# A change to a kernel

A Trainium2 kernel in raw Bass. Each change is traced through the code before it is run; then its result is given, and at the end why.

## The inputs

From the reference program:

~~~python
D_MODEL = 1024
BATCH = 1
SEQ = 512
DEPTH = 2
DEC_BATCH = 8
DEC_SEQ = 1
PAST_LEN = 4096
PAGE_SIZE = 128
N_AB = (DEPTH + 1) // 2
N_C = DEPTH // 2
EPS = 1e-6
D_A = D_MODEL // 2
CONV_W = 31
H_B = 4
D_BV = D_MODEL // 2
D_BK = D_BV // 2
DK_B = D_BK // H_B
DV_B = D_BV // H_B
GATE_RANK = 16
GATE_TAU = 16.0
GLA_CHUNK = 64
D_IN_AB = 2 * D_A + 2 * D_BK + 2 * D_BV + GATE_RANK
H_C = 16
D_NOPE = 64
D_ROPE = 32
D_V = 64
R_Q = 384
R_KV = 256
D_IN_C = R_Q + R_KV + D_ROPE
ROPE_BASE = 10000.0
MLA_SCALE = (D_NOPE + D_ROPE) ** -0.5
Q_BLOCK = 128
H_P = 8
N_KEYS = 128
N_EXPERTS = N_KEYS * N_KEYS
D_KEY = 256
D_HALF = D_KEY // 2
TOPK = 16
PEER_BLOCK = 128
kernel_name = 'hybrid_conv_gla_mla_peer_step'
~~~

The reference program's inputs, by name, type and shape:

~~~text
x_prompt: float32 [1, 512, 1024]
x_sample: float32 [8, 1, 1024]
cache_ckv: float32 [1, 320, 128, 256]
cache_kpe: float32 [1, 320, 128, 32]
state_conv: float32 [1, 8, 30, 512]
state_gla: float32 [1, 8, 4, 64, 128]
page_table: int32 [8, 32]
ab_norm: float32 [1, 1024]
ab_w_in: float32 [1, 1024, 2576]
conv_w: float32 [1, 31, 512]
conv_b: float32 [1, 512]
conv_ln_g: float32 [1, 512]
conv_ln_b: float32 [1, 512]
gla_w_gate: float32 [1, 16, 256]
gla_b_gate: float32 [1, 256]
gla_head_g: float32 [1, 128]
ab_w_out: float32 [1, 1024, 1024]
c_norm: float32 [1, 1024]
c_w_in: float32 [1, 1024, 672]
c_q_norm: float32 [1, 384]
c_kv_norm: float32 [1, 256]
c_w_q_b: float32 [1, 384, 1536]
c_w_uk: float32 [1, 256, 16, 64]
c_w_uv: float32 [1, 256, 16, 64]
c_w_out: float32 [1, 1024, 1024]
ffn_norm: float32 [2, 1024]
peer_w_q: float32 [2, 1024, 2048]
peer_keys: float32 [2, 8, 2, 128, 128]
peer_u: float32 [2, 16384, 1024]
peer_v: float32 [2, 16384, 1024]
final_norm: float32 [1024]
~~~

## The kernel

This version passes the check below. Parts that the changes do not touch are left out, as marked.

~~~python
from contextlib import ExitStack
import numpy as np
import concourse.bass as bass
from concourse import mybir
F32 = mybir.dt.float32
I32 = mybir.dt.int32
U32 = mybir.dt.uint32
ALU = mybir.AluOpType
ACT = mybir.ActivationFunctionType
AX = mybir.AxisListType
D_MODEL, SEQ, DEC_BATCH, PAST_LEN, PAGE = 1024, 512, 8, 4096, 128
EPS = 1e-6
D_A, CONV_W, H_B, D_BV, D_BK, DK_B, DV_B, GATE_RANK = 512, 31, 4, 512, 256, 64, 128, 16
GATE_TAU = 16.0
D_IN_AB = 2 * D_A + 2 * D_BK + 2 * D_BV + GATE_RANK
H_C, D_NOPE, D_ROPE, D_V, R_Q, R_KV = 16, 64, 32, 64, 384, 256
D_IN_C = R_Q + R_KV + D_ROPE
ROPE_BASE = 10000.0
MLA_SCALE = (D_NOPE + D_ROPE) ** -0.5
H_P, N_KEYS, D_KEY, D_HALF, TOPK = 8, 128, 256, 128, 16
# ... lines 21 to 23 left out
NT = SEQ // 128
# ... lines 25 to 39 left out
    def sem(name):
        made.append(nc.alloc_semaphore(prefix + name))
        return made[-1]
# ... lines 43 to 56 left out
def even_layer(nc, w, out, ident, x_sb):
    with ExitStack() as ctx:
        def sb(name, shape, dt=F32):
            return ctx.enter_context(nc.sbuf_tensor("a_" + name, shape, dt))
        sem = signals(nc, ctx, "a_")
# ... lines 62 to 90 left out
        own_seq = sb("own_seq", [DEC_BATCH, DEC_BATCH])
# ... lines 92 to 94 left out
        xs = scratch[:, 0:2 * D_MODEL].rearrange("p (b n) -> p b n", b=2)
# ... lines 96 to 124 left out
        def pair(t, rows=128):
            return t[0:rows, :].rearrange("p (b n) -> p b n", b=2)[:, :, 0:half]
        def halves(ap):
            return ap.rearrange("p (b n) -> p b n", b=2)
        def by_head(t, c, h):
            at = 512 * (h % 2) + 256 * (c % 2) + 128 * (h // 2)
            return ps[t][:, at:at + 128]
# ... lines 132 to 161 left out
        def _(sp):
            for (lo, hi), arrived in zip(W_IN_COLS, w_in_in):
                for k in range(KC):
                    sp.dma_start(w_in[:, k, lo:hi], w["ab_w_in"][0, 128 * k:128 * k + 128, lo:hi]).then_inc(arrived, 16)
            sp.dma_start(masks[:], w["level_masks"]).then_inc(masks_in, 16)
            sp.wait_ge(row_ps, NT + 1)
            sp.dma_start(w_out, w["ab_w_out"][0].rearrange("(k p) n -> p k n", p=128)).then_inc(w_out_in, 16)
# ... lines 169 to 171 left out
            sp.dma_start(out["new_conv_sample"][0, :, 0:PAD - 1, :], w["state_conv"][0, :, 1:PAD, :]).then_inc(stores, 16)
# ... lines 173 to 200 left out
        def _(act):
            act.dma_start(norm_col[:], w["ab_norm_cols"]).then_inc(small_in, 16)
            act.dma_start(conv_wc[:], w["conv_w_cols"]).then_inc(small_in, 16)
            act.dma_start(chan[:], w["chan_cols"]).then_inc(small_in, 16)
            act.dma_start(w_gate[:], w["gla_w_gate"][0]).then_inc(small_in, 16)
            act.dma_start(gate_b[:], w["gate_b_cols"]).then_inc(small_in, 16)
            act.dma_start(head_gain[:], w["gla_head_g"].to_broadcast([128, DV_B])).then_inc(small_in, 16)
            act.dma_start(own_seq[:], w["own_seq"]).then_inc(small_in, 16)
            act.dma_start(st_conv[:], w["state_conv_cols"]).then_inc(state_in, 16)
# ... lines 210 to 212 left out
            def channel_out(j):
# ... lines 214 to 219 left out
                elif j in (K0, K1):
                    ins = nc.scalar.copy(halves(kT[:, j - K0, :]), pair(src))
                elif j in (Q0, Q1):
# ... lines 223 to 264 left out
            for g in range(2):
                act.dma_start(s_smp[:, g], w["state_gla"][0, :, 2 * g:2 * g + 2].rearrange("b h k v -> (h k) b v")).then_inc(state_in, 16)
# ... lines 267 to 297 left out
        def _(dve):
# ... lines 299 to 304 left out
            for t in range(NT + 1):
                n = rows_of(t)
                nc.vector.tensor_tensor_reduce(u[0:n, 2 * (t % 2):2 * (t % 2) + 2, PAD:PAD + 512], x_sb[0:n, t, :].rearrange("p (a b) -> p a b", a=2),
                                               x_sb[0:n, t, :].rearrange("p (a b) -> p a b", a=2), 1.0 / D_MODEL, 0.0,
# ... lines 309 to 414 left out
            for c in range(NT):
# ... lines 416 to 418 left out
                for g in range(2):
                    for h in range(2):
                        rows = slice(64 * h, 64 * h + 64)
                        src = kv_bank(c)[rows, 256 * g + 128 * h:256 * g + 128 * h + 128]
                        if c == 0:
                            last = nc.vector.tensor_copy(state[rows, 1, g, :], src)
                        else:
                            last = nc.vector.scalar_tensor_tensor(out=state[rows, c + 1, g, :], in0=state[rows, c, g, :], scalar=bend[rows, g, c:c + 1],
# ... lines 427 to 447 left out
            def v_block(h):
                if h >= 2:
                    dve.wait_ge(skv_ps, h - 1)
                nc.vector.tensor_tensor(vblk[:, h % 2], bc(v[0:DEC_BATCH, NT, DV_B * h:DV_B * h + DV_B].unsqueeze(1), [DEC_BATCH, DEC_BATCH, DV_B]),
                                        bc(own_seq[:].unsqueeze(2), [DEC_BATCH, DEC_BATCH, DV_B]), ALU.mult).then_inc(vblk_ready, 1)
            v_block(0)
            v_block(1)
            for h in range(H_B):
                rows = slice(64 * (h % 2), 64 * (h % 2) + 64)
                dve.wait_ge(skv_ps, h + 1)
                dve.wait_ge(s_decayed, 2)
                nc.vector.tensor_tensor(s_smp[rows, h // 2], s_smp[rows, h // 2], ps[0][rows, :].rearrange("p (b v) -> p b v", b=DEC_BATCH), ALU.add).then_inc(skv_used, 1)
                if h + 2 < H_B:
                    v_block(h + 2)
            for h in range(H_B):
                dve.wait_ge(so_ps, h + 1)
                step(nc.vector.tensor_tensor(vblk[:, 0], ps[3][0:DEC_BATCH, :].rearrange("p (b v) -> p b v", b=DEC_BATCH),
                                             bc(own_seq[:].unsqueeze(2), [DEC_BATCH, DEC_BATCH, DV_B]), ALU.mult))
# ... lines 466 to 473 left out
        def _(pe):
            for t in range(NT + 1):
# ... lines 476 to 479 left out
                for k in range(KC):
                    last = nc.tensor.transpose(ps[2 + t % 2][:, 128 * k:128 * k + n], xs[0:n, t % 2, 128 * k:128 * k + 128], ident[0:n, 0:n])
                last.then_inc(xT_ps, 1)
            pe.wait_ge(xT_ready, NT + 1)
            def channel_job(j):
# ... lines 485 to 489 left out
                rows = GATE_RANK if j == GLOW else 128
                if j in (L0, L1):
                    pe.wait_ge(job_act, evacuated(GLOW)[1])
                for b in range(2):
                    dst = ps[j % 2][0:rows, 512 * b:512 * b + half]
# ... lines 495 to 497 left out
                    for k in range(KC):
                        last = nc.tensor.matmul(dst, w_in[:, k, JOB_COLS[j]:JOB_COLS[j] + rows], xT[:, k, half * b:half * b + half],
# ... lines 500 to 535 left out
            def last_rows():
                pe.wait_ge(xc_ready, 1)
                for c in range(4):
                    nc.tensor.transpose(ps[2][0:PAD, 128 * c:128 * c + 128], u[:, c, SEQ:SEQ + PAD], ident[:])
                    last = nc.tensor.transpose(ps[2][0:DEC_BATCH, 512 + 128 * c:512 + 128 * c + 128], u[:, c, PAD + SEQ:PAD + TOK], ident[:])
                last.then_inc(tail_ps, 1)
            for l in range(LEVELS + 1):
# ... lines 543 to 548 left out
                for cp in range(2):
# ... lines 550 to 552 left out
                    for c in (2 * cp, 2 * cp + 1):
                        for h in range(H_B):
                            rows = slice(64 * (h % 2), 64 * (h % 2) + 64)
                            last = nc.tensor.matmul(by_head(i % 2, c, h), k_[rows, h // 2, 128 * c:128 * c + 128],
                                                    q_[rows, h // 2, 128 * c:128 * c + 128], start=True, stop=True)
# ... lines 558 to 565 left out
            for c in range(NT):
                for g in range(2):
                    last = nc.tensor.transpose(ps[2][:, 256 * c + 128 * g:256 * c + 128 * g + 128], kD[:, g, 128 * c:128 * c + 128], ident[:])
            last.then_inc(kdt_ps, 1)
            pe.wait_ge(kdt_ready, 1)
            for g in range(2):
                last = nc.tensor.transpose(ps[2][0:DEC_BATCH, 128 * g:128 * g + 128], kT[:, g, SEQ:TOK], ident[:])
# ... lines 573 to 578 left out
            def b_transposed(t):
# ... lines 580 to 585 left out
                for c in range(4):
                    last = nc.tensor.transpose(ps[2][:, n * c:n * c + n], b_rows[0:n, t % 2, 128 * c:128 * c + 128], ident[0:n, 0:n])
                last.then_inc(bT_ps, 1)
            for t in range(NT):
# ... lines 590 to 593 left out
                for h in range(H_B):
                    rows = slice(64 * (h % 2), 64 * (h % 2) + 64)
                    dst = by_head(1 + 2 * (t % 2), 0, h)
                    last = nc.tensor.matmul(dst, attn[:, t // 2, h % 2, t % 2, 128 * (h // 2):128 * (h // 2) + 128], v[:, t, 128 * h:128 * h + 128], start=True, stop=(t == 0))
                    if t:
                        last = nc.tensor.matmul(dst, qB[rows, h // 2, 128 * t:128 * t + 128], state[rows, t, h // 2, :], start=False, stop=True)
# ... lines 600 to 605 left out
            for h in range(H_B):
                rows = slice(64 * (h % 2), 64 * (h % 2) + 64)
# ... lines 608 to 610 left out
                for b in range(2):
                    last = nc.tensor.matmul(ps[0][rows, 512 * b:512 * b + 512], k_rows[:, 64 * h:64 * h + 64],
# ... lines 613 to 615 left out
            for h in range(H_B):
                rows = slice(64 * (h % 2), 64 * (h % 2) + 64)
                if h:
                    pe.wait_ge(so_used, h)
                for b in range(2):
                    last = nc.tensor.matmul(ps[3][0:DEC_BATCH, 512 * b:512 * b + 512], qT[rows, h // 2, SEQ:TOK],
                                            s_smp[rows, h // 2, 4 * b:4 * b + 4, :].rearrange("p b v -> p (b v)"), start=True, stop=True)
# ... lines 623 to 636 left out
RING = 8
GROUP = 2
GROUPS = TOPK // GROUP
NEG = -3.0e38
def peer_layer(nc, w, layer, ident, x_sb):
    with ExitStack() as ctx:
        def sb(name, shape, dt=F32):
            return ctx.enter_context(nc.sbuf_tensor(f"p{layer}_{name}", shape, dt))
        def psum(name, shape):
            return ctx.enter_context(nc.psum_tensor(f"p{layer}_{name}", shape, F32))
        sem = signals(nc, ctx, f"p{layer}_")
        rows = sb("rows", [128, RING, 2 * D_MODEL])
        w_q = sb("w_q", [128, KC, H_P * D_KEY])
        keysT = sb("keysT", [128, 2 * H_P * N_KEYS])
        gain = sb("gain", [128, D_MODEL])
        zero = sb("zero", [128, 128])
        eps = sb("eps", [128, 1])
        iota16 = sb("iota16", [128, TOPK])
        spread = sb("spread", [DEC_BATCH, 128])
        gatherT = sb("gatherT", [128, DEC_BATCH])
        own_k = sb("own_k", [128, TOPK])
        x_cur = sb("x_cur", [128, D_MODEL])
        x_next = sb("x_next", [128, D_MODEL])
        xT = sb("xT", [128, KC, 128])
        xT_first = sb("xT_first", [128, KC, 128])
        sq = sb("sq", [128, D_MODEL])
# ... lines 663 to 687 left out
        ids_lo = sb("ids_lo", [128, TOPK // 2], U32)
        ids_hi = sb("ids_hi", [128, TOPK // 2], U32)
        gate = sb("gate", [128, TOPK])
        dots = sb("dots", [128, 4, GROUP])
        acts = sb("acts", [128, 4, GROUP])
        diag = sb("diag", [128, 4, GROUP, 128])
        acc = psum("acc", [128, D_MODEL])
        turn = psum("turn", [128, D_MODEL])
        q_bank = psum("q_bank", [128, 512])
        s_bank = psum("s_bank", [128, 512])
        loaded, w_q_first, w_q_in, zeroed = sem("loaded"), sem("w_q_first"), sem("w_q_in"), sem("zeroed")
        sq_ready, root_ready, xn_ready, xT_ps, xT_ready, xcur_ready = (sem("sq_ready"), sem("root_ready"), sem("xn_ready"), sem("xT_ps"), sem("xT_ready"), sem("xcur_ready"))
        q_ps, q_ready, s_ps, s_ready, routed, rel_ready, ex_ready = (sem("q_ps"), sem("q_ready"), sem("s_ps"), sem("s_ready"), sem("routed"), sem("rel_ready"), sem("ex_ready"))
        qT_ps, qT_ready, looked = sem("qT_ps"), sem("qT_ready"), sem("looked")
        rt, inv_ready, gates_ready, gate_copied = sem("rt"), sem("inv_ready"), sem("gates_ready"), sem("gate_copied")
# ... lines 703 to 712 stand in the diff
            sp.dma_start(gain[:], w["ffn_norm"][layer:layer + 1, :].to_broadcast([128, D_MODEL])).then_inc(loaded, 16)
            sp.dma_start(iota16[:], w["iota16"]).then_inc(loaded, 16)
            sp.dma_start(spread[:], w["spread"]).then_inc(loaded, 16)
            sp.dma_start(gatherT[:], w["gatherT"]).then_inc(loaded, 16)
            sp.dma_start(own_k[:], w["own_k"]).then_inc(loaded, 16)
            sp.dma_start(keysT[:], w["keysT"][layer]).then_inc(loaded, 16)
            for heads, arrived in (((0, 1), w_q_first), ((1, H_P), w_q_in)):
                cols = slice(D_KEY * heads[0], D_KEY * heads[1])
                for k in range(KC):
                    sp.dma_start(w_q[:, k, cols], w["peer_w_q"][layer, 128 * k:128 * k + 128, cols]).then_inc(arrived, 16)
        @block.gpsimd
# ... lines 724 to 754 stand in the diff
                n = rows_of(t) if isinstance(t, int) else 128
                if not first:
                    act.wait_ge(xn_ready, t)
                    act.sem_inc(paced_act, 1)
                nc.scalar.activation(sq[0:n, :], x_sb[0:n, t, :] if isinstance(t, int) else x_sb[:, bass.ds(t, 1), :].rearrange("p a n -> p (a n)"),
                                     ACT.Square, scale=D_MODEL ** -0.5, accum_out=rstd[0:n, :]).then_inc(sq_ready, 1)
                act.wait_ge(sq_ready, t + 1)
                nc.scalar.activation(rstd[0:n, :], rstd[0:n, :], ACT.Sqrt, bias=eps[0:n, :]).then_inc(root_ready, 1)
# ... lines 763 to 778 left out
            def gelu(i, g):
                act.wait_ge(dotted, i + 1)
                nc.scalar.activation(acts[:, g % 4, :], dots[:, g % 4, :], ACT.Gelu).then_inc(gelud, 1)
            def first_window(h):
                a, b = 2 * h + 1, 2 * h + 2
                i = h * GROUPS
# ... lines 785 to 795 left out
                for g in range(5, GROUPS):
                    gelu(i + g, g)
                exps(b, 128)
            def window(t, h, n, opens=False):
                m = (t + 1) * H_P + h
                i = (t * H_P + h) * GROUPS
# ... lines 802 to 813 left out
                for g in range(3, GROUPS - 1):
                    gelu(i + g, g)
                exps(m, n)
                gelu(i + GROUPS - 1, GROUPS - 1)
# ... lines 818 to 836 left out
            for g in range(H_P // GROUP):
                gelu(NT * H_P * GROUPS + g, g)
        @block.vector
        def _(dve):
            def after(sem_, value):
                dve.wait_ge(sem_, value)
                dve.sem_inc(paced_dve, 1)
            def prepare(t, inverses, first=False):
                n = rows_of(t) if isinstance(t, int) else 128
# ... lines 846 to 850 left out
                nc.vector.scalar_tensor_tensor(out=x_next[0:n, :], in0=x_sb[0:n, t, :] if isinstance(t, int) else x_sb[:, bass.ds(t, 1), :].rearrange("p a n -> p (a n)"),
                                               scalar=rstd[0:n, :], in1=gain[0:n, :], op0=ALU.mult, op1=ALU.mult).then_inc(xn_ready, 1)
            def route(r, m, n, h, inverses):
# ... lines 854 to 889 left out
                def lookup():
# ... lines 891 to 896 left out
                    nc.vector.tensor_tensor(hit[0:n].rearrange("p c k j -> p (c k) j"), bc(splitf[0:n].rearrange("p c k -> p (c k)").unsqueeze(2), [n, 2 * TOPK, TOPK]),
                                            bc(iota16[0:n, :].unsqueeze(1), [n, 2 * TOPK, TOPK]), ALU.is_equal).then_inc(looked, 1)
# ... lines 899 to 903 left out
                    if n == 128:
                        dst = ids[:, bass.ds(m * TOPK, TOPK)] if not isinstance(m, int) else ids[:, m * TOPK:m * TOPK + TOPK]
                    else:
                        dst = smp[0:n, 0, bass.ds(h * TOPK, TOPK)]
                    nc.vector.scalar_tensor_tensor(out=dst, in0=sel[0:n, 0, :], scalar=float(N_KEYS), in1=sel[0:n, 1, :], op0=ALU.mult, op1=ALU.add).then_inc(routed, 1)
                def softmax():
# ... lines 910 to 912 left out
                    if n == 128:
                        dst = gates[:, bass.ds(m * TOPK, TOPK)] if not isinstance(m, int) else gates[:, m * TOPK:m * TOPK + TOPK]
                    else:
                        dst = smp[0:n, 1, bass.ds(h * TOPK, TOPK)]
                    nc.vector.tensor_scalar(dst, ex[0:n, :], ex_inv[0:n, :], None, ALU.mult).then_inc(gates_ready, 1)
                return [first8, next8, pairs, lookup], softmax
            def dot(n, g, table=TOPK // RING):
                for j in range(GROUP):
                    k = g * GROUP + j
                    dve.wait_ge(rows_in[k % RING], (n * table + k // RING + 1) * 16)
                    last = nc.vector.tensor_tensor_reduce(rows[:, k % RING, 0:D_MODEL], rows[:, k % RING, 0:D_MODEL], x_cur[:], 1.0, 0.0,
                                                          ALU.mult, ALU.add, dots[:, g % 4, j:j + 1])
# ... lines 925 to 936 stand in the diff
                nc.vector.tensor_copy(dst[:], src).then_inc(sem_, 1)
            def take_gate(n, made):
                dve.wait_ge(gates_ready, made)
                after(diag_ready, n * GROUPS + 1)
                src = gates[:, n * TOPK:n * TOPK + TOPK] if isinstance(n, int) else gates[:, bass.ds(n * TOPK, TOPK)]
                nc.vector.tensor_copy(gate[:], src).then_inc(gate_copied, 1)
                dve.wait_ge(gate_copied, n + 1)
            def first_window(h):
# ... lines 945 to 948 left out
                for g in range(GROUPS):
                    dot(h, g)
                    if g == 0:
                        copy_ids(ids_hi, h, 8, hi_ready)
                    else:
                        weigh(h * GROUPS + g - 1, g - 1)
                    if 1 <= g < 5:
                        parts_a[g - 1]()
                    if g == 4:
                        dve.wait_ge(routed, b)
                        copy_ids(ids_lo, h + 1, 0, lo_ready)
# ... lines 960 to 963 left out
                weigh(h * GROUPS + GROUPS - 1, GROUPS - 1)
                softmax_b()
            def window(t, h, rows_next, last_head=False, made=None):
                n = t * H_P + h
                m = n + H_P
                parts, softmax = route(m, m, rows_next, h, (t + 1) * (H_P + 1) + h + 2)
                take_gate(n, n + 1 if made is None else made)
                for g in range(GROUPS):
# ... lines 972 to 978 stand in the diff
                        weigh(n * GROUPS + g - 1, g - 1)
                    if 3 <= g < 7:
                        parts[g - 3]()
                softmax()
                weigh(n * GROUPS + GROUPS - 1, GROUPS - 1)
            def next_x(t):
                dve.wait_ge(dotted, t * H_P * GROUPS)
                nc.vector.tensor_copy(x_cur[:], x_next[:]).then_inc(xcur_ready, 1)
                dve.wait_ge(xcur_ready, t + 1)
            def add_to_x(t):
                n = rows_of(t) if isinstance(t, int) else 128
                xt = x_sb[0:n, t, :] if isinstance(t, int) else x_sb[:, bass.ds(t, 1), :].rearrange("p a n -> p (a n)")
                dve.wait_ge(acc_ready, t + 1)
# ... lines 992 to 997 stand in the diff
            nc.vector.tensor_copy(x_cur[:], x_next[:]).then_inc(xcur_ready, 1)
            parts, softmax = route(0, 0, 128, 0, 2)
            for part in parts:
                part()
            dve.wait_ge(routed, 1)
            copy_ids(ids_lo, 0, 0, lo_ready)
            softmax()
            prepare(1, 3)
# ... lines 1006 to 1014 left out
                next_x(t + 1)
                add_to_x(t)
            prepare(NT, NT * (H_P + 1) + 1)
            with dve.Fori(0, H_P - 1) as h:
                window(NT - 1, h, DEC_BATCH)
            window(NT - 1, H_P - 1, DEC_BATCH, last_head=True)
            dve.wait_ge(spread_ps, 1)
            nc.vector.tensor_tensor(smp_hit[:], q_bank[:, 0:256].rearrange("p (a k) -> p a k", k=TOPK), bc(own_k[:].unsqueeze(1), [128, 2 * H_P, TOPK]), ALU.mult).then_inc(smp_step, 1)
# ... lines 1023 to 1028 stand in the diff
            dve.wait_ge(dotted, NT * H_P * GROUPS)
            nc.vector.tensor_copy(x_cur[:], turn[:, :]).then_inc(xcur_ready, 1)
            add_to_x(NT - 1)
            dve.wait_ge(xcur_ready, NT + 1)
            dve.wait_ge(gate_copied, NT * H_P + 1)
            for g in range(H_P // GROUP):
                dot(NT * H_P, g)
                if g:
                    weigh(NT * H_P * GROUPS + g - 1, g - 1, wide=False)
            weigh(NT * H_P * GROUPS + 3, 3, wide=False)
            add_to_x(NT)
        @block.tensor
        def _(pe):
            def transpose_x(t):
                n = rows_of(t) if isinstance(t, int) else 128
                pe.wait_ge(xn_ready, t + 1)
                for k in range(KC):
                    last = nc.tensor.transpose(turn[:, 128 * k:128 * k + n], x_next[0:n, 128 * k:128 * k + 128], ident[0:n, 0:n])
                last.then_inc(xT_ps, 1)
                pe.wait_ge(xT_ready, t + 1)
            def queries(m, h, n, first=False, src=xT):
                if not first:
                    pe.wait_ge(qT_ready, m)
                for k in range(KC):
                    cols = w_q[:, k, bass.ds(h * D_KEY, D_KEY)]
                    last = nc.tensor.matmul(q_bank[0:n, 0:D_KEY], src[:, k, 0:n], cols, start=(k == 0), stop=(k == KC - 1))
                last.then_inc(q_ps, 1)
            def transpose_q(m, n):
                pe.wait_ge(q_ready, m + 1)
                pe.sem_inc(paced_pe, 1)
                for c in range(2):
                    last = nc.tensor.transpose(q_bank[:, 256 + 128 * c:256 + 128 * c + n], q_rows[0:n, 128 * c:128 * c + 128], ident[0:n, 0:n])
                last.then_inc(qT_ps, 1)
            def scores(m, h, n, first=False):
# ... lines 1063 to 1065 left out
                for c in range(2):
                    last = nc.tensor.matmul(s_bank[0:n, 128 * c:128 * c + 128], qT[:, c, 0:n], keysT[:, bass.ds((2 * h + c) * N_KEYS, N_KEYS)], start=True, stop=True)
                last.then_inc(s_ps, 1)
            def open_acc(t, n):
                pe.wait_ge(acc_used, t + 1)
                for b in range(2):
                    nc.tensor.matmul(acc[0:n, 512 * b:512 * b + 512], zero[:, 0:n], keysT[:, 0:512], start=True, stop=False)
            def close_acc(n):
                for b in range(2):
                    last = nc.tensor.matmul(acc[0:n, 512 * b:512 * b + 512], zero[:, 0:n], keysT[:, 0:512], start=False, stop=True)
                last.then_inc(acc_ready, 1)
            def experts(i, g, n):
# ... lines 1078 to 1083 stand in the diff
                    last.then_inc(rows_used, 1)
            def first_window(h):
                a, b = 2 * h + 1, 2 * h + 2
                i = h * GROUPS
                queries(a, h + 1, 128, src=xT_first)
                transpose_q(a, 128)
                scores(a, h + 1, 128)
                experts(i, 0, 128)
# ... lines 1092 to 1097 left out
                for g in range(4, GROUPS):
                    experts(i + g, g, 128)
            def spread_sample():
                pe.wait_ge(gates_ready, (NT + 1) * H_P)
                pe.wait_ge(routed, (NT + 1) * H_P)
                nc.tensor.matmul(q_bank[:, 0:256], spread[:], smp[:].rearrange("p c n -> p (c n)"), start=True, stop=True)
                for b in range(2):
                    last = nc.tensor.matmul(turn[:, 512 * b:512 * b + 512], spread[:], x_next[0:DEC_BATCH, 512 * b:512 * b + 512], start=True, stop=True)
                last.then_inc(spread_ps, 1)
            def window(t, h, n, opens=False, before_last=None):
                m = (t + 1) * H_P + h
                i = (t * H_P + h) * GROUPS
# ... lines 1110 to 1119 left out
                for g in range(2, GROUPS):
                    if g == GROUPS - 1 and before_last:
# ... lines 1122 to 1152 left out
            for g in range(H_P // GROUP):
                experts(NT * H_P * GROUPS + g, g, DEC_BATCH)
            close_acc(DEC_BATCH)
def latent_projections(nc, w, out, ident, x_sb, smp):
    with ExitStack() as ctx:
        def sb(name, shape, dt=F32):
            return ctx.enter_context(nc.sbuf_tensor("c_" + name, shape, dt))
        sem = signals(nc, ctx, "c_")
# ... lines 1161 to 1164 left out
        w_out = sb("w_out", [128, KC, D_MODEL])
# ... lines 1166 to 1168 left out
        cos2 = sb("cos2", [128, NT + 1, D_ROPE])
        sin2 = sb("sin2", [128, NT + 1, D_ROPE])
        eps = sb("eps", [128, 1])
        causal = sb("causal", [128, 128])
        o = sb("o", [128, D_MODEL])
        rstd = sb("rstd", [128, 1])
        rstd2 = sb("rstd2", [128, 2])
        xs = sb("xs", [128, D_MODEL])
# ... lines 1177 to 1205 left out
        def _(sp):
            for dst, name in ((norm_col, "c_norm_cols"), (qn_col, "q_norm_cols"), (cos2, "cos2"), (sin2, "sin2"), (causal, "causal")):
                sp.dma_start(dst[:], w[name]).then_inc(small_in, 16)
            sp.dma_start(kv_gain[:], w["c_kv_norm"].to_broadcast([128, R_KV])).then_inc(small_in, 16)
            sp.dma_start(w_in[:], w["c_w_in"][0].rearrange("(k p) n -> p k n", p=128)).then_inc(w_in_in, 16)
            sp.dma_start(w_qb[:], w["c_w_q_b"][0].rearrange("(k p) n -> p k n", p=128)).then_inc(wqb_in, 16)
            sp.dma_start(w_uk[:], w["c_w_uk"][0].rearrange("(k p) h n -> p k (h n)", p=128)).then_inc(wuk_in, 16)
            sp.dma_start(w_uv[:], w["c_w_uv"][0].rearrange("(k p) h n -> p k (h n)", p=128)).then_inc(wuk_in, 16)
            sp.dma_start(w_out[:], w["c_w_out"][0].rearrange("(k p) n -> p k n", p=128)).then_inc(wout_in, 16)
# ... lines 1215 to 1229 left out
        def _(act):
            def mean_square(t):
# ... lines 1232 to 1236 left out
                nc.scalar.activation(o[0:n, :], x_sb[0:n, t, :], ACT.Square, scale=D_MODEL ** -0.5, accum_out=rstd[0:n, :]).then_inc(sq_ready, 1)
# ... lines 1238 to 1282 left out
        def _(dve):
# ... lines 1284 to 1288 left out
            def rotate(dst, src, n, heads, t, tmp):
                c = bc(cos2[0:n, t, :].unsqueeze(1), [n, heads, D_ROPE])
                nc.vector.tensor_tensor(tmp[0:n, 1, 0:heads, 0:16], src[:, :, 16:32], bc(sin2[0:n, t, 0:16].unsqueeze(1), [n, heads, 16]), ALU.mult)
                nc.vector.tensor_tensor(tmp[0:n, 1, 0:heads, 16:32], src[:, :, 0:16], bc(sin2[0:n, t, 16:32].unsqueeze(1), [n, heads, 16]), ALU.mult)
# ... lines 1293 to 1367 left out
        def _(pe):
            def turn_rows(t):
                n = rows_of(t)
                pe.wait_ge(xs_ready, t + 1)
                for k in range(KC):
                    last = nc.tensor.transpose(ps[3][:, 128 * k:128 * k + n], xs[0:n, 128 * k:128 * k + 128], ident[0:n, 0:n])
                last.then_inc(xT_ps, 1)
            def project(t, part):
                n = rows_of(t)
                at, lo, hi = ((0, 0, R_Q), (512, R_Q, D_IN_C))[part]
                if part == 0:
                    pe.wait_ge(xT_ready, t + 1)
                for k in range(KC):
                    last = nc.tensor.matmul(ps[0][0:n, at:at + hi - lo], xT[:, k, 0:n], w_in[:, k, lo:hi], start=(k == 0), stop=(k == KC - 1))
# ... lines 1382 to 1387 left out
            for t in range(NT + 1):
                n = rows_of(t)
                pe.wait_ge(lat_ready, t + 1)
                for c in range(3):
                    nc.tensor.transpose(ps[3][:, 128 * c:128 * c + n], cq[0:n, 128 * c:128 * c + 128], ident[0:n, 0:n])
                for c in range(2):
                    nc.tensor.transpose(ps[3][:, 512 + 128 * c:512 + 128 * c + n], ckv[0:n, t % 2, 128 * c:128 * c + 128], ident[0:n, 0:n])
                nc.tensor.transpose(ps[3][0:96, 768:768 + n], kz[0:n, t % 2, :], ident[0:n, 0:n]).then_inc(latT_ps, 1)
# ... lines 1396 to 1419 left out
                for h in range(H_C):
                    last = nc.tensor.transpose(ps[h // 8][0:96, 128 * (h % 8):128 * (h % 8) + 128], q[:, h, :], ident[:])
# ... lines 1422 to 1426 left out
                def scores(h):
# ... lines 1428 to 1432 left out
                    nc.tensor.matmul(dst[:, 128 * t:128 * t + 128], ident[:], causal[:], start=False, stop=True).then_inc(s_ps, 1)
                def turn(h):
# ... lines 1435 to 1438 left out
                    for b in range(t + 1):
                        last = nc.tensor.transpose(ps[1][:, 512 * (i % 2) + 128 * b:512 * (i % 2) + 128 * b + 128], prob[:, i % 2, 128 * b:128 * b + 128], ident[:])
# ... lines 1441 to 1459 left out
                for k in range(KC):
                    last = nc.tensor.transpose(ps[3][:, 128 * k:128 * k + 128], o[:, 128 * k:128 * k + 128], ident[:])
# ... lines 1462 to 1469 left out
def latent_sample(nc, w, ident, x_sb, smp):
    B, NQ = DEC_BATCH, 4
    BUFS = 3
    KEYS_8 = 8
    PIECES = NP // KEYS_8
    NB = B * PIECES
    with ExitStack() as ctx:
        def sb(name, shape, dt=F32):
            return ctx.enter_context(nc.sbuf_tensor("d_" + name, shape, dt))
        sem = signals(nc, ctx, "d_")
        w_ukT = sb("w_ukT", [128, H_C // 2, R_KV])
# ... lines 1481 to 1483 left out
        spread = sb("spread", [KEYS_8, 128])
        part = sb("part", [128, 1])
        row_ids = sb("row_ids", [128, NB], I32)
        four = sb("four", [128, NQ])
        ones = sb("ones", [128, 128])
        past = sb("past", [128, BUFS, PIECES, KEYS_8 * (R_KV + D_ROPE)])
        def latent(b, slot, c=None):
            at, n = (R_KV * (slot % KEYS_8), R_KV) if c is None else (R_KV * (slot % KEYS_8) + 128 * c, 128)
            return past[:, b % BUFS, slot // KEYS_8, at:at + n]
        W_OUT_IN = (B - 3) % BUFS
        w_out = past[:, W_OUT_IN].rearrange("p s r -> p (s r)")[:, 0:KC * D_MODEL].rearrange("p (k n) -> p k n", k=KC)
# ... lines 1495 to 1530 left out
        def _(sp):
            sp.dma_start(table[:], w["page_cols"]).then_inc(table_in, 16)
            sp.dma_start(spread[:], w["spread"]).then_inc(table_in, 16)
            sp.dma_start(part[:], w["sixteenth"]).then_inc(table_in, 16)
            sp.dma_start(w_ukT[:], w["w_ukT"]).then_inc(loaded, 16)
            sp.dma_start(four[:], w["four"]).then_inc(loaded, 16)
            sp.dma_start(self_row[:].rearrange("a b r -> a (b r)"), smp["ckv"][:]).then_inc(row_in, 16)
            sp.dma_start(w_uv[:], w["c_w_uv"][0].rearrange("(k p) h n -> p k (h n)", p=128)).then_inc(wout_in, 16)
            sp.wait_ge(o_ps, B - 2)
            sp.dma_start(w_out, w["c_w_out"][0].rearrange("(k p) n -> p k n", p=128)).then_inc(wout_in, 16)
        @block.gpsimd
        def _(pool):
# ... lines 1543 to 1545 left out
            for b in range(B):
                if b >= BUFS:
                    pool.wait_ge(o_ps, b - BUFS + 1)
                for g in range(PIECES):
                    nc.gpsimd.indirect_dma_start(out=past[:, b % BUFS, g, :], out_offset=None, in_=w["cache_rows"],
                                                 in_offset=bass.IndirectOffsetOnAxis(ap=row_ids[:, PIECES * b + g:PIECES * b + g + 1], axis=0)
# ... lines 1552 to 1580 left out
        def _(dve):
# ... lines 1582 to 1589 left out
            nc.vector.tensor_tensor(qpT[:], bc(src.unsqueeze(2), [128, B, NQ, H_C]), bc(four[:].unsqueeze(1).unsqueeze(3), [128, B, NQ, H_C]), ALU.mult).then_inc(qp_ready, 1)
            dve.wait_ge(self_ready, 1)
            dve.wait_ge(consts, 2)
            def largest(b):
# ... lines 1594 to 1596 left out
                nc.vector.tensor_scalar(dmx[:], ident[0:H_C, 0:H_C], mx[:], None, ALU.mult).then_inc(dmx_ready, 1)
# ... lines 1598 to 1651 left out
        def _(pe):
            pe.wait_ge(table_ready, 1)
            nc.tensor.matmul(m_bank[:, 256:256 + NB], spread[:], table_f[:], start=True, stop=True).then_inc(ids_ps, 1)
            pe.wait_ge(ids_ready, 1)
            qn = smp["qn"][:].rearrange("p h n -> p (h n)")
            for a in range(H_C // 2):
                last = nc.tensor.transpose(m_bank[:, 8 * a:8 * a + 8], qn[:, 128 * a:128 * a + 128], ident[0:B, 0:B])
            last.then_inc(qnT_ps, 1)
            for h in range(H_C):
                last = nc.tensor.transpose(turn[1][:, 8 * h:8 * h + 8], smp["qp"][:, h].rearrange("p a d -> p (a d)"), ident[0:B, 0:B])
# ... lines 1662 to 1664 left out
            for h in range(H_C):
                rows = slice(64 * (h % 2), 64 * (h % 2) + 64)
                for c in range(2):
                    at = 512 * (h % 2) + 64 * c + 8 * (h // 2)
                    last = nc.tensor.matmul(turn[0][:, at:at + 8], w_ukT[rows, h // 2, 128 * c:128 * c + 128], qnT[rows, h // 2, :], start=True, stop=True)
# ... lines 1670 to 1685 left out
            def turn_max(b):
                pe.wait_ge(m1_ready, b + 1)
                nc.tensor.transpose(m_bank[0:H_C, 0:128], m1[:], ident[:]).then_inc(m1T_ps, 1)
# ... lines 1689 to 1701 left out
            def turn_out(b):
                pe.wait_ge(o_used, b + 1)
                for c in range(2):
                    last = nc.tensor.transpose(o_bank[b % 2][:, R_KV + H_C * c:R_KV + H_C * c + H_C], o_n[:, 128 * c:128 * c + 128], ident[0:H_C, 0:H_C])
                last.then_inc(olT_ps, 1)
            for b in range(B):
                def turn_pages(g):
# ... lines 1709 to 1715 left out
                    for p in range(NQ):
                        for c in range(2):
                            last = nc.tensor.transpose(turn[1 - i % 2][:, 256 * p + 128 * c:256 * p + 128 * c + 128], latent(b, NQ * g + p, c), ident[:])
                    last.then_inc(turn_ps, 1)
                def group_scores(g):
                    i = b * G + g
                    pe.wait_ge(turn_act if i % 2 else turn_dve, i // 2 + 1)
                    at = NQ * H_C * g
                    nc.tensor.matmul(s_bank[:, at:at + NQ * H_C], kpeT[:, g, :], qpT[:, b].rearrange("p a h -> p (a h)"), start=True, stop=False)
                    for p in range(NQ):
                        for c in range(2):
                            last = nc.tensor.matmul(s_bank[:, at + H_C * p:at + H_C * p + H_C], ckvT[:, i % 2, 256 * p + 128 * c:256 * p + 128 * c + 128], qlT[:, c, b, :],
# ... lines 1728 to 1731 left out
                for g in range(G):
                    if g % 2 == 0:
                        pe.wait_ge(past_in[b % BUFS][g // 2], 16 * (b // BUFS + 1))
                    last = nc.tensor.transpose(turn[0][:, 128 * g:128 * g + 128], past[:, b % BUFS, g // 2, KEYS_8 * R_KV + 128 * (g % 2):KEYS_8 * R_KV + 128 * (g % 2) + 128], ident[:])
# ... lines 1736 to 1763 left out
            for h in range(H_C):
                rows = slice(64 * (h % 2), 64 * (h % 2) + 64)
                for c in range(2):
                    last = nc.tensor.matmul(m_bank[rows, 8 * (h // 2):8 * (h // 2) + 8], w_uv[:, c, 64 * h:64 * h + 64], olT[:, c, h, :], start=(c == 0), stop=(c == 1))
# ... lines 1768 to 1773 left out
def sample_buffers(nc, ctx):
    def sb(name, shape):
        return ctx.enter_context(nc.sbuf_tensor("smp_" + name, shape, F32))
    return {"ckv": sb("ckv", [DEC_BATCH, R_KV]), "ckvT": sb("ckvT", [128, 2, DEC_BATCH]), "kpeT": sb("kpeT", [96, DEC_BATCH]),
            "qn": sb("qn", [DEC_BATCH, H_C, D_NOPE]), "qp": sb("qp", [DEC_BATCH, H_C, 4, D_ROPE])}
def final_norm(nc, w, out, x_sb):
    with ExitStack() as ctx:
        gain = ctx.enter_context(nc.sbuf_tensor("f_gain", [128, D_MODEL], F32))
        eps = ctx.enter_context(nc.sbuf_tensor("f_eps", [128, 1], F32))
        sq = ctx.enter_context(nc.sbuf_tensor("f_sq", [128, D_MODEL], F32))
        rstd = ctx.enter_context(nc.sbuf_tensor("f_rstd", [128, NT + 1], F32))
        sem = signals(nc, ctx, "f_")
# ... lines 1786 to 1792 left out
        def _(sp):
            sp.dma_start(gain[:], w["final_norm"].unsqueeze(0).to_broadcast([128, D_MODEL])).then_inc(gain_in, 16)
# ... lines 1795 to 1800 left out
        def _(act):
            act.wait_ge(eps_set, 1)
            for t in range(NT + 1):
# ... lines 1804 to 1806 left out
                nc.scalar.activation(sq[0:n, :], x_sb[0:n, t, :], ACT.Square, scale=D_MODEL ** -0.5, accum_out=rstd[0:n, t:t + 1]).then_inc(sq_ready, 1)
# ... lines 1808 to 1819 left out
def constants():
    p = np.arange(128)
    masks = np.zeros((128, LEVELS + 1, 128), np.int32)
# ... lines 1823 to 1826 left out
    masks[:, LEVELS, :] = np.eye(128)
    pos = np.full((128, NT + 1), PAST_LEN, np.float32)
    pos[:, 0:NT] = 128 * np.arange(NT)[None, :] + p[:, None]
    inv = np.power(np.float32(ROPE_BASE), -np.arange(D_ROPE // 2, dtype=np.float32) / np.float32(D_ROPE // 2)).astype(np.float32)
    ang = (pos[:, :, None] * inv).astype(np.float32)
    cos, sin = np.cos(ang).astype(np.float32), np.sin(ang).astype(np.float32)
    return {"cos2": np.concatenate([cos, cos], axis=2), "sin2": np.concatenate([-sin, sin], axis=2),
            "causal": np.where(p[None, :] <= p[:, None], 0.0, NEG_MASK).astype(np.float32),
            "four": (p[:, None] // D_ROPE == np.arange(4)[None, :]).astype(np.float32),
            "ident": np.eye(128, dtype=np.float32), "level_masks": masks,
            "own_seq": np.eye(DEC_BATCH, dtype=np.float32),
            "iota16": np.tile(np.arange(TOPK, dtype=np.float32), (128, 1)),
            "spread": (p[None, :] // TOPK == np.arange(DEC_BATCH)[:, None]).astype(np.float32),
            "gatherT": (p[:, None] // TOPK == np.arange(DEC_BATCH)[None, :]).astype(np.float32),
            "sixteenth": (p % TOPK).astype(np.float32)[:, None],
            "own_k": (p[:, None] % TOPK == np.arange(TOPK)[None, :]).astype(np.float32)}
def laid_out(a):
    def cols(v):
        return np.ascontiguousarray(v.reshape(-1, 128).T)
    return {
        "ab_norm_cols": lambda: cols(a["ab_norm"][0]),
        "conv_w_cols": lambda: np.ascontiguousarray(a["conv_w"][0].reshape(CONV_W, 4, 128).transpose(2, 1, 0)),
        "chan_cols": lambda: np.ascontiguousarray(np.stack([cols(a[n][0]) for n in ("conv_b", "conv_ln_g", "conv_ln_b")], axis=1)),
        "gate_b_cols": lambda: cols(a["gla_b_gate"][0]),
        "c_norm_cols": lambda: cols(a["c_norm"][0]),
# ... lines 1852 to 1859 stand in the diff
    }
def program(nc, w, out):
    with ExitStack() as ctx:
        ident = ctx.enter_context(nc.sbuf_tensor("ident", [128, 128], F32))
        x_sb = ctx.enter_context(nc.sbuf_tensor("x_sb", [128, NT + 1, D_MODEL], F32))
        x_in = ctx.enter_context(nc.semaphore("x_in"))
        with nc.Block() as block:
            @block.sync
            def _(sp):
                sp.dma_start(ident[:], w["ident"]).then_inc(x_in, 16)
                for t in range(NT):
                    sp.dma_start(x_sb[:, t, :], w["x_prompt"][0, 128 * t:128 * t + 128, :]).then_inc(x_in, 16)
                sp.dma_start(x_sb[0:DEC_BATCH, NT, :], w["x_sample"][:, 0, :]).then_inc(x_in, 16)
                sp.wait_ge(x_in, 16 * (NT + 2))
        even_layer(nc, w, out, ident, x_sb)
        peer_layer(nc, w, 0, ident, x_sb)
        with ExitStack() as odd:
            smp = sample_buffers(nc, odd)
            latent_projections(nc, w, out, ident, x_sb, smp)
# ... lines 1879 to 1885 stand in the diff
         "new_conv_prompt": (1, 1, PAD, D_A), "new_conv_sample": (1, DEC_BATCH, PAD, D_A),
         "new_gla_prompt": (1, 1, H_B, DK_B, DV_B), "new_gla_sample": (1, DEC_BATCH, H_B, DK_B, DV_B)}
def kernel(**inputs):
    import concourse.bacc as _bacc
    from concourse import mybir as _mybir
    from concourse.bass_utils import run_bass_kernel_spmd as _run
    arrays = {name: np.ascontiguousarray(a) for name, a in inputs.items() if name in _USED}
    arrays.update((k, a) for k, a in constants().items() if k in _USED)
    arrays.update((k, f()) for k, f in laid_out({n: np.asarray(a) for n, a in inputs.items()}).items() if k in _USED)
# ... lines 1895 to 1900 left out
~~~

## The check

Each version is built for the chip and then run in the instruction-level simulator with its race detector on. The run must end, and the outputs must be finite and agree with the reference within bounds. A version can fail by a data race, a semaphore race, a deadlock, NaN or inf, wrong values, a read of memory that it has not written, or a refusal by the build. The simulator fills memory that was never written with NaN and refuses most reads of bytes that still belong to an earlier tile.

## Change 1, to the kernel above

~~~diff
--- before.py
+++ after.py
@@ -703,10 +703,12 @@
         lo_ready, hi_ready, paced = sem("lo_ready"), sem("hi_ready"), sem("paced")
         paced_dve, paced_pe, paced_act = sem("paced_dve"), sem("paced_pe"), sem("paced_act")
         rows_in = [sem(f"rows_in{i}") for i in range(RING)]
+        v_in = [sem(f"v_in{i}") for i in range(RING)]
         dotted, gelud, diag_ready, rows_used, acc_ready, acc_used = (sem("dotted"), sem("gelud"), sem("diag_ready"), sem("rows_used"), sem("acc_ready"), sem("acc_used"))
         spread_ps, smp_step = sem("spread_ps"), sem("smp_step")
         N_LOADED = 16 * 6
         R_STEPS = 18
+        USED_0 = 7
         block = ctx.enter_context(nc.Block())
         @block.sync
         def _(sp):
@@ -724,31 +726,45 @@
         def _(pool):
             nc.gpsimd.memset(zero[:], 0.0).then_inc(zeroed, 1)
             nc.gpsimd.memset(eps[:], EPS).then_inc(zeroed, 1)
-            def gather(k, table_ids):
-                nc.gpsimd.indirect_dma_start(out=rows[:, k % RING, :], out_offset=None, in_=w[f"peer_uv{layer}"],
+            def gather_u(k, table_ids):
+                nc.gpsimd.indirect_dma_start(out=rows[:, k % RING, 0:D_MODEL], out_offset=None, in_=w[f"peer_u{layer}"],
                                              in_offset=bass.IndirectOffsetOnAxis(ap=table_ids[:, k % 8:k % 8 + 1], axis=0)
                                              ).then_inc(rows_in[k % RING], 16)
-            def slot_free(n, k):
-                pool.wait_ge(rows_used, n * TOPK + k - RING + 1)
-                pool.sem_inc(paced, 1)
-            pool.wait_ge(lo_ready, 1)
+            def gather_v(k, table_ids):
+                nc.gpsimd.indirect_dma_start(out=rows[:, k % RING, D_MODEL:2 * D_MODEL], out_offset=None, in_=w[f"peer_v{layer}"],
+                                             in_offset=bass.IndirectOffsetOnAxis(ap=table_ids[:, k % 8:k % 8 + 1], axis=0)
+                                             ).then_inc(v_in[k % RING], 16)
+            def ids_for(n, k):
+                if k == 0:
+                    pool.wait_ge(lo_ready, n + 1)
+                    pool.sem_inc(paced, 1)
+                if k == 8:
+                    pool.wait_ge(hi_ready, n + 1)
+                    pool.sem_inc(paced, 1)
+                return ids_lo if k < 8 else ids_hi
             for k in range(TOPK):
-                if k == 8:
-                    pool.wait_ge(hi_ready, 1)
+                at = ids_for(0, k)
                 if k >= RING:
-                    pool.wait_ge(rows_used, k - RING + 1)
-                gather(k, ids_lo if k < 8 else ids_hi)
+                    pool.wait_ge(dotted, (k - RING) // GROUP + 1)
+                gather_u(k, at)
+                if k >= RING:
+                    pool.wait_ge(rows_used, k - RING + 1 + USED_0)
+                gather_v(k, at)
             with pool.Fori(1, NT * H_P) as n:
                 for k in range(TOPK):
-                    if k % 8 == 0:
-                        pool.wait_ge(lo_ready if k == 0 else hi_ready, n + 1)
-                        pool.sem_inc(paced, 1)
-                    slot_free(n, k)
-                    gather(k, ids_lo if k < 8 else ids_hi)
+                    at = ids_for(n, k)
+                    pool.wait_ge(dotted, n * GROUPS + (k - RING) // GROUP + 1)
+                    pool.sem_inc(paced, 1)
+                    gather_u(k, at)
+                    pool.wait_ge(rows_used, n * TOPK + k - RING + 1 + USED_0)
+                    pool.sem_inc(paced, 1)
+                    gather_v(k, at)
             pool.wait_ge(lo_ready, NT * H_P + 1)
             for k in range(H_P):
-                pool.wait_ge(rows_used, NT * H_P * TOPK + k - RING + 1)
-                gather(k, ids_lo)
+                pool.wait_ge(dotted, NT * H_P * GROUPS + (k - RING) // GROUP + 1)
+                gather_u(k, ids_lo)
+                pool.wait_ge(rows_used, NT * H_P * TOPK + k - RING + 1 + USED_0)
+                gather_v(k, ids_lo)
         @block.scalar
         def _(act):
             def prepare(t, first=False):
@@ -925,12 +941,19 @@
                 last.then_inc(dotted, 1)
             def weigh(i, g, wide=True):
                 dve.wait_ge(gelud, i + 1)
+                dve.wait_ge(rows_used, (i - 3) * GROUP + USED_0)
+                if not isinstance(i, int):
+                    dve.sem_inc(paced_dve, 1)
                 for j in range(GROUP):
                     k = g * GROUP + j
                     dst, unit = (diag[:, g % 4, j, :], ident[:]) if wide else (diag[:, g % 4, j, 0:DEC_BATCH], gatherT[:])
                     last = nc.vector.tensor_scalar(dst, unit, acts[:, g % 4, j:j + 1], gate[:, k:k + 1], ALU.mult, ALU.mult)
                 last.then_inc(diag_ready, 1)
             def copy_ids(dst, n, at, sem_):
+                if at:
+                    dve.wait_ge(rows_used, n * TOPK + USED_0)
+                elif not isinstance(n, int):
+                    dve.wait_ge(v_in[RING - 1], n * 16 * (TOPK // RING) - 16)
                 if not isinstance(n, int):
                     dve.sem_inc(paced_dve, 1)
                 src = ids[:, n * TOPK + at:n * TOPK + at + 8] if isinstance(n, int) else ids[:, bass.ds(n * TOPK + at, 8)]
@@ -972,7 +995,7 @@
                     dot(n, g)
                     if g == 0:
                         copy_ids(ids_hi, n, 8, hi_ready)
-                    if g == 3 and not last_head:
+                    if g == 4 and not last_head:
                         dve.wait_ge(routed, n + 2)
                         copy_ids(ids_lo, n + 1, 0, lo_ready)
                     if g:
@@ -992,6 +1015,7 @@
                 nc.vector.tensor_tensor(xt, xt, acc[0:n, :], ALU.add).then_inc(acc_used, 1)
             dve.sem_inc(diag_ready, 1)
             dve.sem_inc(acc_used, 1)
+            dve.sem_inc(rows_used, USED_0)
             dve.wait_ge(loaded, N_LOADED)
             prepare(0, 1, first=True)
             dve.wait_ge(xn_ready, 1)
@@ -1023,6 +1047,7 @@
             dve.wait_ge(smp_step, 1)
             nc.vector.tensor_reduce(smp_own[:], smp_hit[:], AX.X, ALU.add).then_inc(smp_step, 1)
             dve.wait_ge(smp_step, 2)
+            dve.wait_ge(v_in[RING - 1], 16 * (TOPK // RING) * NT * H_P - 16)
             nc.vector.tensor_copy(ids_lo[:], smp_own[:, 0:H_P]).then_inc(lo_ready, 1)
             dve.wait_ge(diag_ready, NT * H_P * GROUPS + 1)
             nc.vector.tensor_copy(gate[:, 0:H_P], smp_own[:, H_P:2 * H_P]).then_inc(gate_copied, 1)
@@ -1078,6 +1103,9 @@
                 pe.wait_ge(diag_ready, i + 2)
                 for j in range(GROUP):
                     k = g * GROUP + j
+                    pe.wait_ge(v_in[k % RING], (i - g) * (16 * (TOPK // RING) // GROUPS) + 16 * (k // RING + 1))
+                    if not isinstance(i, int):
+                        pe.sem_inc(paced_pe, 1)
                     for b in range(2):
                         last = nc.tensor.matmul(acc[0:n, 512 * b:512 * b + 512], diag[:, g % 4, j, 0:n], rows[:, k % RING, D_MODEL + 512 * b:D_MODEL + 512 * b + 512],
                                                 start=False, stop=False)
@@ -1852,8 +1880,10 @@
         "q_norm_cols": lambda: cols(a["c_q_norm"][0]),
         "w_ukT": lambda: np.ascontiguousarray(a["c_w_uk"][0].reshape(R_KV, H_C // 2, 128).transpose(2, 1, 0)),
         "keysT": lambda: np.ascontiguousarray(a["peer_keys"].transpose(0, 4, 1, 2, 3)).reshape(2, N_KEYS, -1),
-        "peer_uv0": lambda: np.concatenate([a["peer_u"][0], a["peer_v"][0]], axis=1),
-        "peer_uv1": lambda: np.concatenate([a["peer_u"][1], a["peer_v"][1]], axis=1),
+        "peer_u0": lambda: np.ascontiguousarray(a["peer_u"][0]),
+        "peer_u1": lambda: np.ascontiguousarray(a["peer_u"][1]),
+        "peer_v0": lambda: np.ascontiguousarray(a["peer_v"][0]),
+        "peer_v1": lambda: np.ascontiguousarray(a["peer_v"][1]),
         "cache_rows": lambda: np.concatenate([a["cache_ckv"][0].reshape(-1, 8 * R_KV), a["cache_kpe"][0].reshape(-1, 8 * D_ROPE)], axis=1),
         "page_cols": lambda: np.ascontiguousarray(a["page_table"].reshape(-1, 8).T),
         "state_conv_cols": lambda: np.ascontiguousarray(a["state_conv"][0].reshape(DEC_BATCH, PAD, 4, 128).transpose(3, 2, 0, 1)),
@@ -1879,7 +1909,7 @@
             latent_sample(nc, w, ident, x_sb, smp)
         peer_layer(nc, w, 1, ident, x_sb)
         final_norm(nc, w, out, x_sb)
-_USED = ['ab_norm_cols', 'ab_w_in', 'ab_w_out', 'c_kv_norm', 'c_norm_cols', 'c_w_in', 'c_w_out', 'c_w_q_b', 'c_w_uk', 'c_w_uv', 'cache_rows', 'causal', 'chan_cols', 'conv_w_cols', 'cos2', 'ffn_norm', 'final_norm', 'four', 'gate_b_cols', 'gatherT', 'gla_head_g', 'gla_w_gate', 'ident', 'iota16', 'keysT', 'level_masks', 'own_k', 'own_seq', 'page_cols', 'peer_uv0', 'peer_uv1', 'peer_w_q', 'q_norm_cols', 'sin2', 'sixteenth', 'spread', 'state_conv', 'state_conv_cols', 'state_gla', 'w_ukT', 'x_prompt', 'x_sample']
+_USED = ['ab_norm_cols', 'ab_w_in', 'ab_w_out', 'c_kv_norm', 'c_norm_cols', 'c_w_in', 'c_w_out', 'c_w_q_b', 'c_w_uk', 'c_w_uv', 'cache_rows', 'causal', 'chan_cols', 'conv_w_cols', 'cos2', 'ffn_norm', 'final_norm', 'four', 'gate_b_cols', 'gatherT', 'gla_head_g', 'gla_w_gate', 'ident', 'iota16', 'keysT', 'level_masks', 'own_k', 'own_seq', 'page_cols', 'peer_u0', 'peer_u1', 'peer_v0', 'peer_v1', 'peer_w_q', 'q_norm_cols', 'sin2', 'sixteenth', 'spread', 'state_conv', 'state_conv_cols', 'state_gla', 'w_ukT', 'x_prompt', 'x_sample']
 _OUTS = {"y_prompt": (1, SEQ, D_MODEL), "y_sample": (DEC_BATCH, 1, D_MODEL),
          "new_ckv_prompt": (1, 1, SEQ, R_KV), "new_kpe_prompt": (1, 1, SEQ, D_ROPE),
          "new_ckv_sample": (1, DEC_BATCH, 1, R_KV), "new_kpe_sample": (1, DEC_BATCH, 1, D_ROPE),
~~~

### Trace

1. Hunks in order.
- Semaphores: adds `v_in[0..7]` and `USED_0 = 7`.
- Pool: `gather` becomes `gather_u` (columns 0:1024 of `rows` slot k%8, `rows_in`) and `gather_v` (columns 1024:2048, `v_in`). Slot waits split into `dotted` for u and `rows_used` (offset 7) for v.
- `weigh`: new wait on `rows_used`.
- `copy_ids`: a `rows_used` wait for `ids_hi`; a `v_in[7]` wait for `ids_lo`, only when n is not a Python int.
- `window`: the `ids_lo` copy moves from g == 3 to g == 4.
- DVE start: `sem_inc(rows_used, USED_0)`.
- Sample part: `v_in[7]` wait before `ids_lo` is overwritten.
- PE `experts`: `v_in` wait before each row's matmuls.
- Host: `peer_uv*` becomes `peer_u*` and `peer_v*`, also in `_USED`.

2. Names and shapes. `w["peer_u0"]`, `w["peer_v0"]` and the layer-1 pair are built in `laid_out` and listed in `_USED`. Each row holds 1024 floats, matching its half of a `rows` slot. `peer_uv` has no remaining printed reader. SBUF does not grow.

3. Could u overwrite a slot while `dot` reads it? For n = 0, k = 8, Pool waits `dotted >= 1`, and group 0 holds rows 0 and 1. For n = 5, k = 0, the value is 40 + (-8)//2 + 1 = 37: group 4 of head 4 is i = 36, whose completion makes 37. For the sample, k = 0 gives 256 - 3 = 253, group 4 of head 31. The in-place product of `dot` lies in the same half and is finished by then, so the u half is guarded.

4. Could v overwrite a row the PE still reads? n = 0, k = 8 needs `rows_used >= 8`: 7 seed plus one row. n = 5, k = 0 needs 80 - 7 + 7 = 80, which is 73 rows used; row 8 of head 4 is the 73rd. The sample's k = 7 needs 519, which is 512 rows. The values fit one increment per row, as `last.then_inc(rows_used, 1)` has it.

5. Does the PE read v before it lands? The wait is (i-g)*4 + 16*(k//8+1). Head 0, k = 0 gives 16; k = 8 gives 32; head 5, k = 8 gives 160 + 32 = 192. A slot gets 32 per head, so this matches. A later v on that slot cannot fill the count early, because it waits for the preceding row to be used.

6. The seed comes from DVE while the other increments come from PE: can a PE increment arrive first and satisfy a wait wrongly? `experts` waits `diag_ready >= i + 2`, which needs a completed `weigh`; every `weigh` follows `dve.sem_inc(rows_used, USED_0)` in the DVE stream, and its own wait at i = 0 needs value 1. The seed therefore precedes every PE increment. The i = 4 wait is 2 + 7 = 9, meaning group 0's two rows were consumed before diag slot 0 is rewritten.

7. Deadlock? Pool alternates u(k), v(k), so v(8) blocks u(9) until row 0 is used. Row 0 needs `weigh(0)`, issued after `dot(1)`, which needs only u(2) and u(3). At k = 8 of head n, `hi_ready` needs `copy_ids(ids_hi)`, which waits until all n*16 earlier rows are used. Those need the last `weigh` of head n-1, which precedes `dot(n, 0)`. At k = 0, `lo_ready` needs u(9), for `dot(n-1, 4)`, and v(7) of head n-1, both issued by Pool before that point. `spread_sample` waits for gates and ids made before the last `weigh`. No cycle appears in the printed lines.

8. Index tiles. Every gather reads `ids_lo` or `ids_hi`, and v gathers now read them too. For `ids_hi` the wait n*16 + 7 means every v row of head n-1 was consumed by the PE, after its own `v_in` wait. That covers all eight gathers from `ids_hi`; their u partners were covered by `dot`.

9. `ids_lo` in a rolled loop: for target N the wait is 32N - 16, which is completion of v(7) of head N-1. What covers v(1) to v(6)? Each increments a different semaphore. In the old code, `dot` groups 0 to 3 had waited on all eight `rows_in` before the copy. Now those waits count only the u gathers. The u(9) arrival waited by `dot(n, 4)` goes back through v(8)'s `rows_used` wait to row 0 alone, hence v(0). DVE's preceding `weigh(8n+2, 2)` waits for 2(8n-1) rows, which stops inside head n-1.

10. So v(4) to v(6) are tied to the overwriting `tensor_copy` only by lying earlier on the same Pool queue than v(7) and u(9); v(1) to v(3) also lie behind PE's `v_in` waits in `experts`, which reach DVE through `s_ready` or, in `first_window`, `gelud`. The Trainium skill's DMA page says completion is not FIFO per issuing engine and that completion semaphores are the ordering available; it also says a later descriptor's completion implies an earlier one on that engine's queue has finished reading. Whether an index read counts as part of descriptor generation, before v(7) is issued, or belongs to the outstanding DMA until its completion, is not stated there.

11. `ids_lo` with an integer n: `elif not isinstance(n, int)` skips the wait altogether. Target 0 needs none, being first. A call of `window` with integer t and h reaches `copy_ids(ids_lo, n + 1, 0, ...)` with no `v_in` wait unless `last_head` is set. The printed `window(NT - 1, H_P - 1, ..., last_head=True)` avoids it. `first_window` routes 2h+1 and 2h+2, and `window` has a `made` argument for a nonstandard gate count, suggesting a separate window for head 7 of tile 0; its call stands in left-out lines. If it has integer arguments, v(7) lacks a completion wait as well. This is conditional; step 9 is in printed code.

12. Sample: 16*2*32 - 16 = 1008 is head 31's v(7), the same single-semaphore cover. By then DVE has passed `spread_ps`, but `spread_sample` appears to run before the final experts, so this alone does not close v(14) and v(15), which read `ids_hi`. The immediately preceding `dot` calls waited u(15) of head 31; u(15) was issued after v(14), whose `rows_used` wait covers rows up to 6. Rows 0 to 6 are thereby consumed, and v(7) is waited directly, so this overwrite is closed.

13. Weighing. Slot halves, PE reads, diag reuse, `ids_hi` and the sample copy are closed by counts. The open place is the `ids_lo` overwrite at g == 4, where gathers v(4) to v(6) still lack completion waits and an integer call may lack v(7)'s too. If the detector treats index reads as part of each outstanding gather and Pool queue order does not cover them, it should report unordered access to `ids_lo`. If Pool queue order covers those reads, the version should pass. The forecast leans to the data race, with real uncertainty.

Verdict before the run: it fails with a data race (chance of passing: 45 in 100).

### Result

The version passed the check. It also gave the right result on a Trainium2 chip.

## Why change 1 passed

A near version failed with a data race:

~~~text
RaceCondition: Single-core race (core 0)
WRITE(p0_diag) without proper synchronization with prior op READ(p0_diag) which is PE instruction #1096, but this WRITE is only synchronized with PE instructions through #1094.
Prior Instruction I-3992 :  PE Matmult out=[dt.float32@p0_acc_set+512:[[1024, 128], [1, 512]]] in=[dt.float32@p0_rows_set+15872:[[16384, 128], [1, 512]], dt.float32@p0_diag_set+896:[[1024, 128], [1, 128]]] start_tensor_calc=False stop_tensor_calc=False tile_size=(128, 128) tile_position=(0, 0)  update:S[p0_rows_used]++1
[cut]
~~~

From that version to this one (the hunks that bear on the fault; 5 others are left out):

~~~diff
--- before.py
+++ after.py
@@ -709,4 +709,5 @@
         N_LOADED = 16 * 6
         R_STEPS = 18
+        USED_0 = 7
         block = ctx.enter_context(nc.Block())
         @block.sync
@@ -941,4 +942,7 @@
             def weigh(i, g, wide=True):
                 dve.wait_ge(gelud, i + 1)
+                dve.wait_ge(rows_used, (i - 3) * GROUP + USED_0)
+                if not isinstance(i, int):
+                    dve.sem_inc(paced_dve, 1)
                 for j in range(GROUP):
                     k = g * GROUP + j
@@ -1012,5 +1016,5 @@
             dve.sem_inc(diag_ready, 1)
             dve.sem_inc(acc_used, 1)
-            dve.sem_inc(rows_used, 1)
+            dve.sem_inc(rows_used, USED_0)
             dve.wait_ge(loaded, N_LOADED)
             prepare(0, 1, first=True)
~~~

The riskiest place is the reuse of `diag` by the last `weigh` of a head. Writing slot g%4 for group i overwrites what group i-4 read, so 2(i-3) rows must be finished: (i-4+1)*GROUP.

In the unchanged kernel, the `rows_used` wait before each gather (`slot_free` in the loop) gave this. `dot` of group i waits for row 2i+1, whose gather waited until row 2i-7 was used. That was exactly enough.

After the split, u waits only for `dotted`. Row 2i+1's u comes after v of row 2i on the Pool queue, which waited only for row 2i-8. Most `weigh` calls follow `dot` of group i+1 and get two more rows; the last of a head run by `window`, group 8n+7, does not, and is one row short.

The message fits: `p0_diag_set+896` is slot 3, j = 1, and `p0_rows_set+15872` is slot 7. The WRITE is ordered through #1094, likely the previous row's last matmul, but not #1096.

`dve.wait_ge(rows_used, (i - 3) * GROUP + USED_0)` closes it: for i = 7 it needs 15, the 7 seed plus rows 0 to 7. The seed keeps i = 0 at 1 instead of negative. The rule comes from code and message.

The trace in hindsight. The forecast of step 13 went wrong; the counts and conditions of steps 9 to 11 hold. Step 10 admitted that the time of the index read was unknown, yet step 13 forecast a race from "still lack completion waits". It leaned to the reading that `ids_lo` stays in use until each gather's data lands.

The printed order points the other way. Before the copy at g == 4, `dot(n, 4)` waits for u(9), which Pool issues after v(1) to v(7). The DMA page says that Q7 cores compute SWDGE descriptors before an SDMA engine moves bytes, so the indices are likely consumed by then. The page does not state that for the index operand, but it made the race far less sure. The same order also weakens step 11's integer case; its call is not printed. The simulator accepted the passing version; the chip's result was also right.

Step 6 recounted the new `weigh` wait correctly for i = 4, but never asked what would order `diag` without it at group 8n+7.

To carry over. When one gather with one slot wait is split into two, list every buffer that the old wait protected indirectly, here `diag`, and recount the cover at the last group of a loop, where no later `dot` helps.
